# A change to a kernel

A Trainium2 kernel in raw Bass. Each change is traced through the code before it is run; then its result is given, and at the end why.

## The inputs

From the reference program:

~~~python
D_MODEL = 1024
BATCH = 1
SEQ = 1024
DEPTH = 2
DEC_BATCH = 1
DEC_SEQ = 32
PAST_LEN = 512
CHUNK = 64
QBLOCK = 128
N_A = DEPTH // 2
N_B = DEPTH - N_A
H_A = 8
DK_A = D_MODEL // (2 * H_A)
DV_A = D_MODEL // H_A
QK_A = H_A * DK_A
V_A = H_A * DV_A
IN_A = 2 * QK_A + 2 * V_A + 2 * H_A
H_B = 8
HD_B = D_MODEL // (2 * H_B)
K_B = H_B * 2 * HD_B
V_B = H_B * 2 * HD_B
Q_B = H_B * 2 * HD_B
D_FF = 4 * D_MODEL
EPS = 1e-6
NEG_INF = -1e30
kernel_name = 'yoco_mlstm_diffattn_stream_step'
_drawn_inputs = setup_inputs
def setup_inputs(seed: int = 0) -> dict:
    key = jax.random.key(seed)
    ks = jax.random.split(key, 32)
    def nrm(k, shape, scale):
        return jax.random.normal(k, shape, jnp.float32) * scale
    return {
        'x_prompt': nrm(ks[0], (BATCH, SEQ, D_MODEL), 1.0),
        'x_sample': nrm(ks[1], (DEC_BATCH, DEC_SEQ, D_MODEL), 1.0),
        'cache_k': nrm(ks[2], (DEC_BATCH, PAST_LEN, H_B, 2, HD_B), 1.0),
        'cache_v': nrm(ks[3], (DEC_BATCH, PAST_LEN, H_B, 2 * HD_B), 1.0),
        'state_c': nrm(ks[4], (N_A, DEC_BATCH, H_A, DK_A, DV_A), 0.5),
        'state_n': nrm(ks[5], (N_A, DEC_BATCH, H_A, DK_A), 0.5),
        'state_m': nrm(ks[6], (N_A, DEC_BATCH, H_A), 1.0),
        'w_in_a': nrm(ks[7], (N_A, D_MODEL, IN_A), D_MODEL ** -0.5),
        'b_i_a': nrm(ks[8], (N_A, H_A), 0.1),
        'b_f_a': 3.0 + nrm(ks[9], (N_A, H_A), 0.5),
        'g_h_a': 1.0 + nrm(ks[10], (N_A, V_A), 0.02),
        'w_out_a': nrm(ks[11], (N_A, V_A, D_MODEL), V_A ** -0.5),
        'g_kv': 1.0 + nrm(ks[12], (D_MODEL,), 0.02),
        'w_kv': nrm(ks[13], (D_MODEL, K_B + V_B), D_MODEL ** -0.5),
        'w_q_b': nrm(ks[14], (N_B, D_MODEL, Q_B), D_MODEL ** -0.5),
        'lambda_q1': nrm(ks[15], (N_B, HD_B), 0.1),
        'lambda_k1': nrm(ks[16], (N_B, HD_B), 0.1),
        'lambda_q2': nrm(ks[17], (N_B, HD_B), 0.1),
        'lambda_k2': nrm(ks[18], (N_B, HD_B), 0.1),
        'g_sub_b': 1.0 + nrm(ks[19], (N_B, V_B), 0.02),
        'w_o_b': nrm(ks[20], (N_B, V_B, D_MODEL), V_B ** -0.5),
        'g_mix_pre': 1.0 + nrm(ks[21], (DEPTH, D_MODEL), 0.02),
        'g_mix_post': 1.0 + nrm(ks[22], (DEPTH, D_MODEL), 0.02),
        'g_ffn_pre': 1.0 + nrm(ks[23], (DEPTH, D_MODEL), 0.02),
        'g_ffn_post': 1.0 + nrm(ks[24], (DEPTH, D_MODEL), 0.02),
        'w_up': nrm(ks[25], (DEPTH, D_MODEL, D_FF), D_MODEL ** -0.5),
        'w_down': nrm(ks[26], (DEPTH, D_FF, D_MODEL), D_FF ** -0.5),
    }
def setup_inputs(seed=0):
    import zlib
    import numpy as np
    out = dict(_drawn_inputs(seed))
    spreads = {}
    factors = {'g_h_a': 3.607,
     'g_kv': 2.857,
     'lambda_k2': 3.9,
     'g_sub_b': 5.544,
     'g_mix_post': 2.903,
     'g_ffn_pre': 3.21,
     'g_ffn_post': 3.373}
    for name, (base, spread) in spreads.items():
        noise = np.random.default_rng([zlib.crc32(name.encode()), seed]).standard_normal(out[name].shape)
        drawn = base * np.exp(spread * noise) if base else spread * noise
        out[name] = __import__('jax').numpy.asarray(drawn.astype(out[name].dtype))
    for name, factor in factors.items():
        out[name] = (out[name] * factor).astype(out[name].dtype)
    return out
~~~

## The kernel

This version passes the check below. Parts that the changes do not touch are left out, as marked.

~~~python
from contextlib import ExitStack
import math
import concourse.bass as bass
from concourse import mybir
F32 = mybir.dt.float32
F32R = mybir.dt.float32r
ALU = mybir.AluOpType
ACT = mybir.ActivationFunctionType
AX = mybir.AxisListType.X
P = 128
D = 1024
KB = D // P
SEQ, DEC = 1024, 32
T = SEQ + DEC
NG = 3
G = T // NG
PAST = 512
H = 8
DK, DV = 64, 128
LC = 128
NT = SEQ // P
NCH = NT + 1
NPAIR = H // 2
DFF = 4 * D
FFG = DFF // 512
EPS = 1e-6
NEG = -1e30
LAM_INIT = 0.8 - 0.6 * math.exp(-0.3)
ATT_SCALE = 64 ** -0.5
K_SCALE = DK ** -0.5
SCOL = SEQ + PAST
NKEY = SCOL + DEC
# ... lines 33 to 37 left out
U_WO = U_Q + KB
# ... lines 39 to 43 left out
G_Q = G_KV + NG * N_KV
G_WO = G_Q + NG * KB
G_MLP1 = G_WO + NG * KB
RING = 6
# ... lines 48 to 50 left out
def stream_step(nc, x_prompt, x_sample, cache_k, cache_v, state_c, state_n, state_m, w_in, b_i, b_f, g_h, w_out,
# ... lines 52 to 54 left out
    with ExitStack() as ctx:
        def sb(name, shape, dt=F32, scope=ctx):
            return scope.enter_context(nc.sbuf_tensor(name, shape, dt))
        sems = {}
        def sem(name):
            if name not in sems:
                sems[name] = ctx.enter_context(nc.semaphore(name))
            return sems[name]
        X = sb("X", [P, KB, T])
        XH = sb("XH", [P, KB, T], F32R)
        XL = sb("XL", [P, KB, T], F32R)
        WR = sb("WR", [P, 2, D])
        WH = sb("WH", [P, 2, D], F32R)
        WL = sb("WL", [P, 2, D], F32R)
        RB = sb("RB", [P, T])
        STG = sb("STG", [P, 2, T])
        SQ = sb("SQ", [P, T])
        TV = sb("TV", [P, 3, NCH])
        ident = sb("ident", [P, P])
        ones = sb("ones", [P, 1])
        GN = sb("GN", [P, len(GAINS) * KB])
        lam = sb("lam", [P, 8])
        half = sb("half", [P, NCH])
        mean_eps = sb("mean_eps", [P, 2])
# ... lines 79 to 102 stand in the diff
        rows = Y
        XG = Y[:, :, :].rearrange("p k t -> p (k t)")[:, 0:2 * D].rearrange("p (j b t) -> p j b t", j=2, b=KB)
        with ExitStack() as sc:
            HH = sb("HH", [P, 4, T], F32R, sc)
# ... lines 107 to 111 left out
        with ExitStack() as sc:
            WG = sb("WG", [P, KB, 16], F32, sc)
            WGH = sb("WGH", [P, KB, 40], F32R, sc)
            WGL = sb("WGL", [P, KB, 40], F32R, sc)
# ... lines 116 to 118 left out
            XT = sb("XT", [P, 4, D], F32, sc)
        with ExitStack() as sc:
            CH = sb("CH", [P, 2, 16, LC], F32, sc)
# ... lines 122 to 136 left out
        PS = ctx.enter_context(nc.psum_tensor("PS", [P, 8, 512], F32))
        def gcol(name, k):
            j = GAINS.index(name) * KB
            return GN[:, j + k:j + k + 1] if isinstance(k, int) else GN[:, bass.ds(k + j, 1)]
        def grp(g):
            return slice(g * G, (g + 1) * G)
# ... lines 143 to 155 left out
        class Chunk:
# ... lines 157 to 163 left out
            def number(self, c):
                return MS[self.f, self.par, c, :]
        FILL0 = U_PROJ + 17
        TPT = 2 * (NT + 1)
        class Tile:
            def __init__(self, q, m):
# ... lines 170 to 176 stand in the diff
                self.q0, self.k0 = (SEQ, SEQ) if s else (self.i * P, 0)
                self.blocks = [(b, P if b < 4 or not s else DEC) for b in range(-(-self.keys // P))]
                self.v0 = NT if s else 0
                self.f = slice(0, self.L)
                self.sample = s
            def bank(self, m, c):
                return 2 * m + (self.i % 2 if self.i < 4 else c // 512)
            def score(self, m):
# ... lines 185 to 205 stand in the diff
        SUMS = {"b0y": 24, "b0x": 31, "b1y": 55, "b1x": 62, "b2y": 86, "b2x": 93, "b3y": 117}
        POOL_Y = 6
        RAW_PAIR = {"b0": 0, "b2": 1}
        BOUNDS = {n: i for i, n in enumerate(["b0", "b1", "b2", "b3"])}
        @block.sync
        def _(sp):
# ... lines 212 to 264 left out
        def _(pe):
            mm_done, bank_free, w_lo = sem("mm_done"), sem("bank_free"), sem("w_lo")
            def three(out, lh, ll, rh, rl, start, stop):
                pe.matmul(out, lh, rh, start=start, stop=False)
                pe.matmul(out, lh, rl, start=False, stop=False)
                return pe.matmul(out, ll, rh, start=False, stop=stop)
            def unit(s, w_count, g0):
                pe.wait_ge(w_lo, w_count)
                for g in range(NG):
                    bank = PS[:, 3 * s + g, 0:G]
                    pe.wait_ge(bank_free, g0 + (g + 1))
                    for k in range(KB):
                        ws = slice(k * P, k * P + P)
                        mm = three(bank, WH[:, s, ws], WL[:, s, ws], XH[:, k, grp(g)], XL[:, k, grp(g)],
                                   k == 0, k == KB - 1)
                    mm.then_inc(mm_done, 1)
            def dense(u0, g0, n=KB):
# ... lines 282 to 288 stand in the diff
                    pe.wait_ge(sem("x_lo"), KB * SPLITS[split] + k + 1)
                    ws = slice(k * P, k * P + P)
                    for s in range(n):
                        for g in range(NG):
                            mm = three(PS[:, 3 * s + g, 0:G], WH[:, s, ws], WL[:, s, ws], XH[:, k, grp(g)],
# ... lines 294 to 299 stand in the diff
                    L = P if t < NT else DEC
                    mm = pe.matmul(PS[0:L, 7, t:t + 1], SQ[:, t * P:t * P + L], ones[:, :], start=True, stop=True)
                mm.then_inc(sem("tok_sum"), 1)
            def spread_rms(name):
                n = NORMS[name]
                pe.wait_ge(sem("tok_pow"), n + 1)
                for t in range(NCH):
                    L = P if t < NT else DEC
                    if t == NT:
                        pe.wait_ge(sem("rb"), 3 * n + 1)
                    mm = pe.matmul(PS[:, 6 + t // 4 % 2, (t % 4) * P:(t % 4) * P + L],
# ... lines 311 to 315 left out
            pe.wait_ge(sem("ident"), 2)
# ... lines 317 to 486 left out
            first_pair(U_Q, G_Q, "n2", 1)
            def att_scores(t, first):
                for m in range(2):
                    r = slice(64 * m, 64 * m + 64)
# ... lines 491 to 555 stand in the diff
                for k in range((i0 % 24) // 3, (i0 % 24) // 3 + 4):
                    ws = slice(k * P, k * P + P)
                    mm = three(PS[:, 7, 0:G], WH[:, s, ws], WL[:, s, ws], XH[:, k, grp(g)], XL[:, k, grp(g)],
                               k == 0, k == KB - 1)
                if i0 % 24 == 12:
                    mm.then_inc(mm_done, 1)
            def att_cache(q, t):
                pe.wait_ge(sem("ck_in"), 32 * q + (16 * t.hp + 16))
                pe.wait_ge(bank_free, 6 * q + (RING + G_Q + 3 * (t.hp + 1)))
                for b in range(4):
# ... lines 566 to 594 stand in the diff
            boundary("b3", None, None)
            pe.wait_ge(sem("x_new"), KB * 4)
            for t in range(NCH):
                L = P if t < NT else DEC
# ... lines 599 to 601 left out
                for b in range(KB):
                    mm = pe.transpose(PS[0:L, 2 * (t % 4) + b // 4, (b % 4) * P:(b % 4) * P + P],
# ... lines 604 to 606 left out
        def _(act):
            mm_done, bank_free, w_hi = sem("mm_done"), sem("bank_free"), sem("w_hi")
# ... lines 609 to 772 left out
                act.activation(XH[:, k, :], Y[:, k, :], ACT.Copy).then_inc(sem("x_hi"), 1)
# ... lines 774 to 799 left out
                        act.activation(XH[:, k, :], X[:, k, :], ACT.Copy, scale=gcol(pre, k)).then_inc(sem("x_hi"), 1)
# ... lines 801 to 863 left out
            def queries_in(blocks):
                for k in blocks:
                    act.activation(XH[:, k, :], X[:, k, :], ACT.Copy, scale=gcol("mix_pre1", k)).then_inc(sem("x_hi"), 1)
# ... lines 867 to 871 left out
                act.wait_ge(sem(f"kv_st{s}"), 32 * 8)
            for a in range(2):
# ... lines 874 to 998 stand in the diff
            boundary("b3", None, None, None)
            for t in range(NCH):
                act.wait_ge(sem("y_turned"), t + 1)
                act.activation(y_half(t, 0), PS[0:P if t < NT else DEC, 2 * (t % 4), :], ACT.Copy).then_inc(sem("y_out_a"), 1)
        @block.vector
        def _(dve):
            mm_done, bank_free, w_hi, w_lo = sem("mm_done"), sem("bank_free"), sem("w_hi"), sem("w_lo")
            def split_lo(s, u1):
                dve.wait_ge(w_hi, u1)
                dve.tensor_tensor(WL[:, s, :], WR[:, s, :], WH[:, s, :].bitcast(F32), ALU.subtract).then_inc(w_lo, 1)
# ... lines 1009 to 1011 left out
            def token_rms(name):
                n = NORMS[name]
                if name != "n0":
                    dve.wait_ge(sem("tok_sum"), n)
                    dve.tensor_copy(TV[:, 0, 0:NT], PS[:, 7, 0:NT])
                    dve.tensor_copy(TV[0:DEC, 0, NT:NCH], PS[0:DEC, 7, NT:NCH]).then_inc(sem("tok_var"), 1)
                else:
                    dve.wait_ge(sem("x_sumsq"), NCH)
                    dve.sem_inc(sem("tok_var"), 1)
                dve.wait_ge(sem("tok_var"), 2 * n + 1)
                dve.tensor_scalar(TV[:, 1, :], TV[:, 0, :], 1.0 / D, EPS, ALU.mult, ALU.add).then_inc(sem("tok_var"), 1)
            def x_lo(k, gain, name):
                dve.wait_ge(sem("x_hi"), KB * SPLITS[name] + k + 1)
                if gain is None:
# ... lines 1026 to 1032 stand in the diff
            dve.memset(half[:, :], -0.5)
            dve.memset(mean_eps[:, 0:1], 1.0 / P)
            dve.memset(mean_eps[:, 1:2], EPS)
            dve.memset(ones[:, :], 1.0)
            dve.sem_inc(bank_free, RING)
            dve.sem_inc(sem("x_cp_d"), 2)
# ... lines 1039 to 1074 left out
                ins.then_inc(sem("lam"), 1)
                dve.wait_ge(sem("lam"), link[0])
# ... lines 1077 to 1364 left out
            for k in range(KB):
                x_lo(k, "mix_pre1", "n2")
# ... lines 1367 to 1456 stand in the diff
            boundary("b2", "mix_post1", "ffn_pre1", U_MLP1, G_MLP1)
            mlp(1, U_MLP1, G_MLP1)
            boundary("b3", "ffn_post1", None)
            for t in range(NCH):
                dve.wait_ge(sem("y_turned"), t + 1)
                dve.tensor_copy(y_half(t, 1), PS[0:P if t < NT else DEC, 2 * (t % 4) + 1, :]).then_inc(sem("y_out_d"), 1)
        @block.gpsimd
        def _(pool):
# ... lines 1465 to 1467 left out
            pool.memset(ident[:, :], 0.0).then_inc(sem("ident"), 1)
            pool.wait_ge(sem("ident"), 1)
            pool.affine_select(out=ident[:, :], in_=ident[:, :], compare_op=ALU.not_equal, fill=1.0, base=0,
                               pattern=[[-1, P]], channel_multiplier=1).then_inc(sem("ident"), 1)
# ... lines 1472 to 1506 left out
            def mlp(l, g0):
                def group(j, first=False):
                    for n in range(12):
                        if first and n < 6:
                            pool.wait_ge(sem("raw_scaled"), 6 * l + n + 1)
                        else:
                            pool.wait_ge(sem("bank_free"), RING + 36 * j + (g0 + n + 1))
# ... lines 1514 to 1518 left out
            boundary("b0", 0)
            mlp(0, G_MLP0)
# ... lines 1521 to 1554 stand in the diff
_INS = ['x_prompt', 'x_sample', 'cache_k', 'cache_v', 'state_c', 'state_n', 'state_m', 'w_in_a', 'b_i_a', 'b_f_a',
        'g_h_a', 'w_out_a', 'g_kv', 'w_kv', 'w_q_b', 'lambda_q1', 'lambda_k1', 'lambda_q2', 'lambda_k2', 'g_sub_b',
        'w_o_b', 'g_mix_pre', 'g_mix_post', 'g_ffn_pre', 'g_ffn_post', 'w_up', 'w_down']
_OUTS = [(1, SEQ, D), (1, DEC, D), (1, 1, H, DK, DV), (1, 1, H, DK), (1, 1, H), (1, SEQ, H, 2, 64), (1, SEQ, H, 128),
         (1, 1, H, DK, DV), (1, 1, H, DK), (1, 1, H), (1, DEC, H, 2, 64), (1, DEC, H, 128)]
def kernel(**inputs):
# ... lines 1561 to 1566 left out
    for name in _INS:
        a = _np.ascontiguousarray(inputs[name])
        arrays[f"in_{name}"] = a
        args.append(nc.dram_tensor(f"in_{name}", a.shape, _mybir.dt.from_np(a.dtype), kind="ExternalInput").ap())
    for i, shape in enumerate(_OUTS):
        args.append(nc.dram_tensor(f"out_{i}", shape, _mybir.dt.float32, kind="ExternalOutput").ap())
# ... lines 1573 to 1578 left out
~~~

## The check

Each version is built for the chip and then run in the instruction-level simulator with its race detector on. The run must end, and the outputs must be finite and agree with the reference within bounds. A version can fail by a data race, a semaphore race, a deadlock, NaN or inf, wrong values, a read of memory that it has not written, or a refusal by the build. The simulator fills memory that was never written with NaN and refuses most reads of bytes that still belong to an earlier tile. The race detector takes semaphore waits and drains, with what follows from them, as order. Queue order serves between TensorE's matmuls and transposes, except in the row-tile case below; on another engine it does not order a compute instruction's write after an earlier compute instruction's read, whatever the distance. It also counts as data races, when nothing orders them, two engines on one PSUM bank and 32-partition quadrant, reads included; two matmuls from different row tiles of one tiling mode into one bank and quadrant; and two Pool instructions in which different Q7 cores both read or both write the same 16 partitions, the cores being counted from each operand's start partition. A wait on an engine's compute instruction covers its earlier compute instructions. Most reads of SBUF or PSUM bytes last written under another tensor's name are refused, padding included.

## Change 1, to the kernel above

~~~diff
--- before.py
+++ after.py
@@ -79,24 +79,21 @@
         bg = sb("bg", [H, 4])
         MP = sb("MP", [H, NCH])
         with ExitStack() as sc:
-            VR = sb("VR", [P, 13, P], F32, sc)
+            KK = sb("KK", [P, 2, NKEY], F32, sc)
+            VV = sb("VV", [P, 2, 13, P], F32, sc)
+            QQ = sb("QQ", [P, 2, T], F32, sc)
             CK = sb("CK", [P, 4, P], F32, sc)
-            KH = sb("KH", [P, NKEY], F32R, sc)
-            KL = sb("KL", [P, NKEY], F32R, sc)
-            QH = sb("QH", [P, 2, T], F32R, sc)
-            QL = sb("QL", [P, 2, T], F32R, sc)
-            VH = sb("VH", [P, 13, P], F32R, sc)
-            VL = sb("VL", [P, 13, P], F32R, sc)
-            P0 = sb("P0", [P, 2, D], F32, sc)
-            P1 = sb("P1", [P, D], F32, sc)
-            TH = sb("TH", [P, 2, KB, P], F32R, sc)
-            TL = sb("TL", [P, 2, KB, P], F32R, sc)
-            OC = sb("OC", [P, 2, P], F32, sc)
-            ON = sb("ON", [P, 2, P], F32, sc)
-            AS = sb("AS", [P, 6, 16], F32, sc)
-            MA = sb("MA", [P, P], F32R, sc)
-            MB = sb("MB", [P, P], F32R, sc)
-        QR, KR, OTS = STG[:, 0, :], STG[:, 1, :], SQ[:, :]
+            P0 = sb("P0", [P, 3, D], F32, sc)
+            P1 = sb("P1", [P, 2, D], F32, sc)
+            TT = sb("TT", [P, 2, KB, P], F32, sc)
+            OC = sb("OC", [P, 2, NCH, P], F32, sc)
+            SQS = sb("SQS", [P, NCH, P], F32, sc)
+            AS = sb("AS", [P, 6, 4], F32, sc)
+            SM = sb("SM", [P, 2, 2, NCH], F32, sc)
+            HS = sb("HS", [P, 4, NCH], F32, sc)
+            MA = sb("MA", [P, P], F32, sc)
+            MB = sb("MB", [P, P], F32, sc)
+        OTS, OTL = SQ[:, :], STG[:, 0, :]
         with ExitStack() as sc:
             OT = sb("OT", [P, 2, NCH, P], F32, sc)
         Y = sb("Y", [P, KB, T])
@@ -170,7 +167,7 @@
                 self.hp, self.i = (m % TPT) // (NT + 1), m % (NT + 1)
                 self.n = TPT * q + m
                 self.h = 2 * q + m // (NT + 1)
-                self.par, self.slot = m % 2, m % 6
+                self.par, self.third, self.slot = m % 2, m % 3, m % 6
                 s = self.i == NT
                 self.L = DEC if s else P
                 self.keys = PAST + DEC if s else (self.i + 1) * P
@@ -185,21 +182,28 @@
                 if self.keys <= 512:
                     return PS[self.f, self.bank(m, 0), 0:self.keys]
                 return PS[self.f, 2 * m:2 * m + 2, :].rearrange("p a b -> p (a b)")[:, 0:self.keys]
-            def turned(self, T4):
+            def turned(self):
                 out = []
                 for b in range(0, len(self.blocks), 4):
                     w = min(4, len(self.blocks) - b)
                     if self.sample and b == 4:
-                        out.append((PS[0:DEC, 5, 0:self.L], T4[0:DEC, self.par, 4, self.f]))
+                        out.append((PS[0:DEC, 5, 0:self.L], TT[0:DEC, self.par, 4, self.f]))
                     else:
                         out.append((PS[:, 4 + b // 4, 0:w * self.L].rearrange("p (t q) -> p t q", t=w),
-                                    T4[:, self.par, b:b + w, self.f]))
+                                    TT[:, self.par, b:b + w, self.f]))
                 return out
             def number(self, c, w=1):
                 return AS[self.f, self.slot, c:c + w]
+            def total(self, m):
+                return SM[self.f, self.hp, m, self.i:self.i + 1]
+            def first_map(self):
+                return P0[self.f, self.third, 0:self.keys]
+            def second_map(self):
+                return P1[self.f, self.par, 0:self.keys]
         FILL = (2, 3, 4, 5, 6, 7)
         TAKE = (4, 6, 8)
-        SPLIT = (5, 7, 8)
+        OUT_ROUND = (6, 7, 8)
+        ATT_SET = 8
         PH = {n: i + 1 for i, n in enumerate(PHASES)}
         NORMS = {n: i for i, n in enumerate(["n0", "b0y", "b0x", "b1y", "b1x", "b2y", "b2x", "b3y"])}
         SPLITS = {n: i for i, n in enumerate(["h", "b0", "b1", "n2", "wo", "b2"])}
@@ -282,7 +286,7 @@
                 with pe.Fori(1, n // 2) as i:
                     for s in range(2):
                         unit(s, 2 * i + (u0 + s + 1), 6 * i + (g0 + 3 * s))
-            def first_pair(u0, g0, split, n=2):
+            def first_pair(u0, g0, split, n=2, behind=None):
                 pe.wait_ge(w_lo, u0 + n)
                 pe.wait_ge(bank_free, g0 + RING)
                 for k in range(KB):
@@ -294,6 +298,8 @@
                                        XL[:, k, grp(g)], k == 0, k == KB - 1)
                             if k == KB - 1:
                                 mm.then_inc(mm_done, 1)
+                    if behind is not None:
+                        behind(k)
             def token_sums(name):
                 pe.wait_ge(sem("sq_sum"), SUMS[name])
                 for t in range(NCH):
@@ -491,65 +497,62 @@
                     back = 1 if t.i in (0, 4, 5, 6, 7, 8) else 2
                     if not (first and t.i < back and t.hp == 0):
                         pe.wait_ge(sem("a_exp"), 2 * t.n + (m + 1 - 2 * back))
-                    if first and t.hp == 0 and m == 0:
-                        pe.wait_ge(sem("q_lo"), (t.q0 + t.L - 1) // G + 1)
-                    elif t.i == 0 and m == 0:
-                        pe.wait_ge(sem("q_lo"), 3 * t.h + 3)
                     if t.i == 0 and m == 0:
-                        pe.wait_ge(sem("k_lo"), t.h + 1)
+                        pe.wait_ge(bank_free, 3 * t.h + (RING + G_Q + 3))
+                        pe.wait_ge(sem(f"k_in{t.hp}"), 16 * t.h + (32 - 16 * t.hp))
                     if t.sample:
                         if m == 0:
-                            pe.wait_ge(sem("kc_lo"), t.h + 1)
+                            pe.wait_ge(sem("kc_in"), t.h + 1)
                         pe.sem_inc(sem("sample_step"), 1)
+                    q = QQ[r, t.hp, t.q0:t.q0 + t.L]
                     for c in range(0, t.keys, 512):
                         w = min(512, t.keys - c)
-                        out = PS[t.f, t.bank(m, c), 0:w]
-                        kh, kl = KH[r, t.k0 + c:t.k0 + c + w], KL[r, t.k0 + c:t.k0 + c + w]
-                        qs = slice(t.q0, t.q0 + t.L)
-                        pe.matmul(out, QH[r, t.hp, qs], kh, start=True, stop=False)
-                        if not t.sample and c + w == t.keys:
-                            pe.matmul(PS[t.f, t.bank(m, c), w - P:w], MA[r, :], MB[r, :], start=False, stop=False,
-                                      skip_group_check=True)
-                        pe.matmul(out, QH[r, t.hp, qs], kl, start=False, stop=False)
-                        mm = pe.matmul(out, QL[r, t.hp, qs], kh, start=False, stop=True)
+                        masked = not t.sample and c + w == t.keys
+                        mm = pe.matmul(PS[t.f, t.bank(m, c), 0:w], q, KK[r, t.hp, t.k0 + c:t.k0 + c + w],
+                                       start=True, stop=not masked, skip_group_check=True)
+                        if masked:
+                            mm = pe.matmul(PS[t.f, t.bank(m, c), w - P:w], MA[r, :], MB[r, :], start=False, stop=True,
+                                           skip_group_check=True)
                     mm.then_inc(sem("a_scores"), 1)
             def att_turn(t):
-                pe.wait_ge(sem("a_tlo"), t.n)
+                pe.wait_ge(sem("a_t"), t.n)
                 pe.wait_ge(sem("a_comb"), t.n + 1)
                 if t.sample:
                     pe.sem_inc(sem("sample_step"), 1)
                 for b, K in t.blocks:
                     mm = pe.transpose(PS[0:K, 4 + b // 4, (b % 4) * t.L:(b % 4 + 1) * t.L],
-                                      P0[t.f, t.par, b * P:b * P + K], ident[t.f, t.f])
+                                      P0[t.f, t.third, b * P:b * P + K], ident[t.f, t.f])
                 mm.then_inc(sem("a_turned"), 1)
             def att_values(t, first):
-                pe.wait_ge(sem("a_tlo"), t.n + 1)
-                if not first:
-                    pe.wait_ge(sem("a_otc"), t.n - 1)
-                elif t.n >= 1:
+                pe.wait_ge(sem("a_t"), t.n + 1)
+                if not (first and t.n < 1):
                     pe.wait_ge(sem("a_oc"), t.n)
                 if t.i == 0:
-                    pe.wait_ge(sem("v_lo"), t.h + 1)
+                    pe.wait_ge(sem(f"v_in{t.hp}"), 24 * t.h + (48 - 24 * t.hp))
                 if t.sample:
-                    pe.wait_ge(sem("vc_lo"), t.h + 1)
                     pe.sem_inc(sem("sample_step"), 1)
                 for b, K in t.blocks:
-                    k = slice(0, K)
-                    mm = three(PS[t.f, 6, 0:P], TH[k, t.par, b, t.f], TL[k, t.par, b, t.f], VH[k, t.v0 + b, :],
-                               VL[k, t.v0 + b, :], b == 0, b == len(t.blocks) - 1)
+                    mm = pe.matmul(PS[t.f, 6, 0:P], TT[0:K, t.par, b, t.f], VV[0:K, t.hp, t.v0 + b, :],
+                                   start=b == 0, stop=b == len(t.blocks) - 1)
                 mm.then_inc(sem("a_out"), 1)
-            def att_out(t, end):
-                pe.wait_ge(sem("a_oc"), t.n + (1 if end else 2))
-                pe.wait_ge(sem("a_on"), t.n + 1)
-                if t.sample:
+            def att_out(h, hp, r, taken):
+                pe.wait_ge(sem("a_oc"), taken)
+                pe.wait_ge(sem("a_on"), h + 1)
+                pe.wait_ge(sem("a_otc"), 3 * h + r)
+                if r == 2:
                     pe.sem_inc(sem("sample_step"), 1)
-                pe.transpose(PS[:, 6, P:P + t.L], ON[t.f, t.par, :], ident[t.f, t.f]).then_inc(sem("a_oT"), 1)
+                for j in range(4 * r, min(4 * r + 4, NCH)):
+                    L = P if j < NT else DEC
+                    c = (j % 4) * P
+                    mm = pe.transpose(PS[:, 6, c:c + L], OC[0:L, hp, j, :], ident[0:L, 0:L])
+                mm.then_inc(sem("a_oT"), 1)
             def att_fill(q, t):
                 s = (t.hp + 1) % 2
                 i0 = 12 * FILL.index(t.i)
                 g = i0 // 24
                 unit0 = G_Q + 3 * (t.hp + 1)
                 if i0 == 0:
+                    pe.wait_ge(sem("kc_in"), t.h + 1)
                     pe.wait_ge(w_lo, 2 * q + (U_Q + t.hp + 2))
                 if i0 % 24 == 0:
                     pe.wait_ge(bank_free, 6 * q + (RING + unit0 + g))
@@ -566,29 +569,32 @@
                     mm = pe.transpose(PS[:, 7, b * P:b * P + P], CK[:, b, :], ident[:, :])
                 mm.then_inc(sem("a_ckT"), 1)
             def att_turn_of_loop(q, first=False, last=False):
-                for m in range(TPT + (4 if last else 0)):
+                for m in range(TPT + (3 if last else 0)):
                     t = Tile(q, m)
-                    fill = m < TPT and t.i in FILL and not (last and t.hp == 1)
                     if m < TPT:
                         att_scores(t, first)
-                    if m - 1 < TPT and not (first and m < 1):
-                        att_turn(Tile(q, m - 1))
-                    if not (first and m < 4):
-                        att_out(Tile(q, m - 4), m - 4 == TPT - 1)
+                    if m - 2 < TPT and not (first and m < 2):
+                        att_turn(Tile(q, m - 2))
+                    if m < TPT and t.i in OUT_ROUND and not (first and t.hp == 0):
+                        att_out(t.h - 1, 1 - t.hp, OUT_ROUND.index(t.i), t.n - 3)
                     if m < TPT and t.i == 0:
                         att_cache(q, t)
-                    if fill:
-                        if t.i == 1:
-                            pe.wait_ge(sem("kc_lo"), t.h + 1)
+                    if m < TPT and t.i in FILL and not (last and t.hp == 1):
                         att_fill(q, t)
-                    if m - 2 < TPT and not (first and m < 2):
-                        att_values(Tile(q, m - 2), first and m < 4)
-            pe.wait_ge(sem("mask_r"), 1)
+                    if not (first and m < 3):
+                        o = Tile(q, m - 3)
+                        if m < TPT and t.i in OUT_ROUND and not (first and t.hp == 0):
+                            pe.wait_ge(sem("a_otc"), 3 * t.h + (OUT_ROUND.index(t.i) - 2))
+                        att_values(o, first)
+            pe.wait_ge(sem("att_set"), ATT_SET)
             att_turn_of_loop(0, first=True)
             with pe.Fori(1, NPAIR - 1) as q:
                 att_turn_of_loop(q)
             att_turn_of_loop(NPAIR - 1, last=True)
-            first_pair(U_WO, G_WO, "wo")
+            def out_behind(k):
+                if 3 <= k < 6:
+                    att_out(H - 1, 1, k - 3, TPT * NPAIR)
+            first_pair(U_WO, G_WO, "wo", 2, out_behind)
             dense(U_WO, G_WO)
             boundary("b2", U_MLP1, G_MLP1)
             mlp(1, U_MLP1, G_MLP1)
@@ -874,125 +880,98 @@
                 act.activation(lam[:, 2 + a:3 + a], lam[:, a:a + 1], ACT.Exp).then_inc(sem("lam_exp"), 1)
             ck = cache_k[0].rearrange("(t p) h a d -> h p t (a d)", p=P)
             cv = cache_v[0].rearrange("(t p) h d -> h p t d", p=P)
-            def load_k(h):
-                act.dma_start(KR, kT_s[h]).then_inc(sem("k_in"), 16)
+            def load_k(h, s):
+                act.dma_start(KK[:, s, 0:SEQ], kT_s[h][:, 0:SEQ]).then_inc(sem(f"k_in{s}"), 16)
+                act.dma_start(KK[:, s, SCOL:NKEY], kT_s[h][:, SEQ:T]).then_inc(sem(f"k_in{s}"), 16)
             def load_ck(h):
                 act.dma_start(CK[:, :, :], ck[h]).then_inc(sem("ck_in"), 16)
-            def load_v(h):
-                act.dma_start(VR[:, 0:NT, :], vp[h]).then_inc(sem("v_in"), 16)
-                act.dma_start(VR[:, NT:NT + 4, :], cv[h]).then_inc(sem("vc_in"), 16)
-                act.dma_start(VR[0:DEC, NT + 4, :], vs[h]).then_inc(sem("vs_in"), 16)
-            def split_k(h1, a_scores):
-                act.wait_ge(sem("k_in"), 16 * h1)
-                if a_scores is not None:
-                    act.wait_ge(sem("a_scores"), a_scores)
-                act.activation(KH[:, 0:SEQ], KR[:, 0:SEQ], ACT.Copy).then_inc(sem("k_hi"), 1)
-            def split_q(h, s, g):
-                act.wait_ge(bank_free, 3 * h + (RING + G_Q + g + 1))
-                act.activation(QH[:, s, grp(g)], QR[:, grp(g)], ACT.Copy).then_inc(sem("q_hi"), 1)
+            def load_v(h, s):
+                act.dma_start(VV[:, s, 0:NT, :], vp[h]).then_inc(sem(f"v_in{s}"), 16)
+                act.dma_start(VV[:, s, NT:NT + 4, :], cv[h]).then_inc(sem(f"v_in{s}"), 16)
+                act.dma_start(VV[0:DEC, s, NT + 4, :], vs[h]).then_inc(sem(f"v_in{s}"), 16)
             def att_extras(q, t, first, last):
                 h, more = t.h, not (last and t.hp == 1)
                 if t.i == 0:
                     act.wait_ge(sem("a_ckT"), h + 1)
-                    act.wait_ge(sem("a_scores"), 2 * t.n)
-                    act.activation(KH[:, SCOL:NKEY], KR[:, SEQ:T], ACT.Copy)
-                    act.activation(KH[:, SEQ:SCOL], PS[:, 7, :], ACT.Copy).then_inc(sem("kc_hi"), 1)
+                    act.activation(KK[:, t.hp, SEQ:SCOL], PS[:, 7, :], ACT.Copy).then_inc(sem("kc_in"), 1)
                     split_hi(t.hp, q + (U_Q // 2 + 1), 6 * q + (G_Q + 3 * (t.hp + 1)))
-                if t.i == 1:
-                    act.wait_ge(sem("v_in"), 16 * h + 16)
+                if t.i == 2 and more:
+                    load_k(h + 1, 1 - t.hp)
+                    load_ck(h + 1)
+                if t.i == 4 and more:
                     if not (first and t.hp == 0):
-                        act.wait_ge(sem("a_out"), t.n - 2)
-                    act.activation(VH[:, 0:NT, :], VR[:, 0:NT, :], ACT.Copy).then_inc(sem("v_hi"), 1)
-                if t.i == 2 and more:
-                    act.wait_ge(sem("kc_lo"), h + 1)
-                    load_k(h + 1)
-                    load_ck(h + 1)
-                if t.i == 3:
-                    act.wait_ge(sem("vc_in"), 16 * h + 16)
-                    act.wait_ge(sem("vs_in"), 16 * h + 16)
-                    if not (first and t.hp == 0):
-                        act.wait_ge(sem("a_out"), t.n - 3)
-                    act.activation(VH[:, NT:NT + 4, :], VR[:, NT:NT + 4, :], ACT.Copy)
-                    act.activation(VH[0:DEC, NT + 4, :], VR[0:DEC, NT + 4, :], ACT.Copy).then_inc(sem("vc_hi"), 1)
-                if t.i == 5 and more:
-                    act.wait_ge(sem("v_lo"), h + 1)
-                    act.wait_ge(sem("vc_lo"), h + 1)
-                    load_v(h + 1)
-                if t.i == 8 and more:
-                    split_k(h + 2, 2 * t.n)
-                if t.i in SPLIT and more:
-                    split_q(h + 1, (t.hp + 1) % 2, SPLIT.index(t.i))
+                        act.wait_ge(sem("a_out"), t.n - 4)
+                    load_v(h + 1, 1 - t.hp)
+                if t.i == 3 and not (first and t.hp == 0):
+                    att_square(h - 1, 1 - t.hp)
                 if not more:
-                    if 1 <= t.i < H:
+                    if 1 <= t.i < H - 1:
                         k = t.i - 1
                         act.wait_ge(sem(f"o_in{k % 2}"), 16 * (k // 2 + 1))
                         act.activation(XH[:, k, :], STG[:, k % 2, :], ACT.Copy, scale=gcol("sub", k))\
                             .then_inc(sem("x_hi"), 1)
-                    if t.i < H - 1:
+                    if t.i < H - 2:
                         k = t.i
-                        act.wait_ge(sem("q_lo"), NG * H)
-                        act.wait_ge(sem("kc_lo"), H)
-                        act.wait_ge(sem("o_st"), 32 * (k + 1))
+                        act.wait_ge(sem("o_st"), 16 * (k + 1))
                         if k >= 2:
                             act.wait_ge(sem("x_lo"), KB * SPLITS["wo"] + k - 1)
                         act.dma_start(STG[:, k % 2, :], o_s[k]).then_inc(sem(f"o_in{k % 2}"), 16)
-            def att_sumsq(t):
-                act.wait_ge(sem("a_oc"), t.n + 1)
-                act.activation(ON[t.f, t.par, :], OC[t.f, t.par, :], ACT.Square, scale=t.number(6), accum_out=t.number(8))\
-                    .then_inc(sem("a_ss"), 1)
+            def att_square(h, hp):
+                act.wait_ge(sem("a_oc"), 9 * h + 9)
+                act.wait_ge(sem("a_ss"), h)
+                act.activation(SQS[:, :, :], OC[:, hp, :, :], ACT.Square).then_inc(sem("a_sq"), 1)
             def att_exp(t, m, first):
                 act.wait_ge(sem("a_max"), 2 * t.n + (m + 1))
-                if m == 0 and not (first and t.n < 2):
-                    act.wait_ge(sem("a_turned"), t.n - 1)
-                if m == 1:
-                    act.wait_ge(sem("a_comb"), t.n)
-                dst = P0[t.f, t.par, 0:t.keys] if m == 0 else P1[t.f, 0:t.keys]
-                act.activation(dst, t.score(m), ACT.Exp, bias=t.number(m),
-                               accum_out=t.number(4 + m)).then_inc(sem("a_exp"), 1)
-            def att_take_out(t, first, last):
-                if t.i == 0 and not (first and t.hp == 0):
-                    act.wait_ge(sem("o_st"), 32 * t.h)
-                act.wait_ge(sem("a_oT"), t.n + 1)
-                act.activation(OTS[:, t.q0:t.q0 + t.L], PS[:, 6, P:P + t.L], ACT.Copy)\
-                    .then_inc(sem("a_otc"), 1)
-                if t.i in (NT - 1, NT) and not (last and t.hp == 1):
-                    act.wait_ge(sem("a_otc"), t.n + 1)
-                    c = slice(0, SEQ) if t.i == NT - 1 else slice(SEQ, T)
-                    act.dma_start(o_s[t.h][:, c], OTS[:, c]).then_inc(sem("o_st"), 16)
-            def att_turned_hi(t, first):
+                if m == 0 and not (first and t.n < 3):
+                    act.wait_ge(sem("a_turned"), t.n - 2)
+                if m == 1 and not (first and t.n < 2):
+                    act.wait_ge(sem("a_comb"), t.n - 1)
+                act.activation(t.first_map() if m == 0 else t.second_map(), t.score(m), ACT.Exp, bias=t.number(m),
+                               accum_out=t.total(m)).then_inc(sem("a_exp"), 1)
+            def att_out(h, r, dst):
+                act.wait_ge(sem("a_oT"), 3 * h + (r + 1))
+                c = slice(512 * r, min(512 * r + 512, T))
+                act.activation(dst[:, c], PS[:, 6, 0:c.stop - c.start], ACT.Copy).then_inc(sem("a_otc"), 1)
+            def att_turned(t, first):
                 act.wait_ge(sem("a_turned"), t.n + 1)
                 if not (first and t.n < 2):
                     act.wait_ge(sem("a_out"), t.n - 1)
-                for src, dst in t.turned(TH):
+                for src, dst in t.turned():
                     ins = act.activation(dst, src, ACT.Copy)
-                ins.then_inc(sem("a_thi"), 1)
-            load_k(0)
+                ins.then_inc(sem("a_t"), 1)
+            load_k(0, 0)
             load_ck(0)
-            load_v(0)
-            split_k(1, None)
-            for g in range(NG):
-                split_q(0, 0, g)
+            load_v(0, 0)
+            act.wait_ge(sem("att_set"), ATT_SET)
             def att_turn_of_loop(q, first=False, last=False):
-                for m in range(TPT + (4 if last else 0)):
+                for m in range(TPT + (2 if last else 0)):
                     t = Tile(q, m)
+                    if m - 2 < TPT and not (first and m < 2):
+                        att_turned(Tile(q, m - 2), first)
+                    out = m < TPT and t.i in OUT_ROUND and not (first and t.hp == 0)
+                    if out:
+                        if t.i == OUT_ROUND[0]:
+                            act.wait_ge(sem("o_st"), 16 * (t.h - 1))
+                        att_out(t.h - 1, OUT_ROUND.index(t.i), OTS)
                     if m < TPT:
                         att_exp(t, 0, first)
-                    if not (first and m < 4):
-                        att_take_out(Tile(q, m - 4), first, last and m >= 4)
-                    if m - 1 < TPT and not (first and m < 1):
-                        att_turned_hi(Tile(q, m - 1), first)
-                    if m < TPT:
                         att_exp(t, 1, first)
-                    if m - 3 < TPT and not (first and m < 3):
-                        att_sumsq(Tile(q, m - 3))
-                    if m < TPT:
                         att_extras(q, t, first, last)
+                    if out and t.i == OUT_ROUND[2] and not (last and t.hp == 1):
+                        act.wait_ge(sem("a_otc"), 3 * t.h)
+                        act.dma_start(o_s[t.h - 1], OTS).then_inc(sem("o_st"), 16)
             att_turn_of_loop(0, first=True)
             with act.Fori(1, NPAIR - 1) as q:
                 att_turn_of_loop(q)
             att_turn_of_loop(NPAIR - 1, last=True)
-            act.wait_ge(sem("a_otc"), TPT * NPAIR)
-            act.activation(XH[:, KB - 1, :], OTS, ACT.Copy, scale=gcol("sub", KB - 1)).then_inc(sem("x_hi"), 1)
+            act.wait_ge(sem("a_otc"), 3 * (H - 1))
+            act.activation(XH[:, KB - 2, :], OTS, ACT.Copy, scale=gcol("sub", KB - 2)).then_inc(sem("x_hi"), 1)
+            att_square(H - 1, 1)
+            act.wait_ge(sem("x_lo"), KB * SPLITS["wo"] + KB - 2)
+            for r in range(3):
+                att_out(H - 1, r, OTL)
+            act.wait_ge(sem("a_otc"), 3 * H)
+            act.activation(XH[:, KB - 1, :], OTL, ACT.Copy, scale=gcol("sub", KB - 1)).then_inc(sem("x_hi"), 1)
             dense_hi(G_WO, U_WO)
             boundary("b2", "ffn_pre1", U_MLP1, G_MLP1)
             mlp(1, U_MLP1, G_MLP1)
@@ -1026,7 +1005,7 @@
                     dve.tensor_tensor(XL[:, k, :], Y[:, k, :], XH[:, k, :].bitcast(F32), ALU.subtract)\
                         .then_inc(sem("x_lo"), 1)
                     return
-                src = X[:, k, :] if name != "wo" else STG[:, k % 2, :] if k < KB - 1 else OTS
+                src = X[:, k, :] if name != "wo" else STG[:, k % 2, :] if k < KB - 2 else OTS if k < KB - 1 else OTL
                 dve.scalar_tensor_tensor(XL[:, k, :], src, gcol(gain, k), XH[:, k, :].bitcast(F32),
                                          ALU.mult, ALU.subtract).then_inc(sem("x_lo"), 1)
             dve.memset(TV[:, :, :], 1.0)
@@ -1367,90 +1346,76 @@
             dve.wait_ge(sem("lam_exp"), 2)
             ln(dve.tensor_tensor(lam[:, 4:5], lam[:, 3:4], lam[:, 2:3], ALU.subtract))
             ln(dve.tensor_scalar(lam[:, 5:6], lam[:, 4:5], LAM_INIT, None, ALU.subtract))
-            dve.wait_ge(sem("mask_in"), 5)
-            dve.tensor_copy(MA[:, :], P0[:, 0, 0:P])
-            dve.tensor_copy(MB[:, :], P0[:, 0, P:2 * P]).then_inc(sem("mask_r"), 1)
-            def take_q(g, n, bank=None):
+            def take_q(g, n, s, bank):
                 dve.wait_ge(mm_done, n)
-                dve.scalar_tensor_tensor(QR[:, grp(g)], PS[:, 7 if bank is None else bank, 0:G], ATT_SCALE, RB[:, grp(g)],
+                dve.scalar_tensor_tensor(QQ[:, s, grp(g)], PS[:, bank, 0:G], ATT_SCALE, RB[:, grp(g)],
                                          ALU.mult, ALU.mult).then_inc(bank_free, 1)
-            def lower(o, a, hi):
-                return dve.tensor_tensor(o, a, hi.bitcast(F32), ALU.subtract)
-            def split_k(h1):
-                dve.wait_ge(sem("k_hi"), h1)
-                lower(KL[:, 0:SEQ], KR[:, 0:SEQ], KH[:, 0:SEQ]).then_inc(sem("k_lo"), 1)
-            def split_q(h, s, g):
-                dve.wait_ge(sem("q_hi"), 3 * h + (g + 1))
-                lower(QL[:, s, grp(g)], QR[:, grp(g)], QH[:, s, grp(g)]).then_inc(sem("q_lo"), 1)
-            split_k(1)
+            dve.wait_ge(sem("att_set"), ATT_SET)
             for g in range(NG):
-                take_q(g, G_Q + g + 1, g)
-            for g in range(NG):
-                split_q(0, 0, g)
-            def att_extras(q, t, last):
+                take_q(g, G_Q + g + 1, 0, g)
+            def att_extras(q, t, first, last):
                 h, more = t.h, not (last and t.hp == 1)
                 if t.i == 0:
-                    dve.wait_ge(sem("kc_hi"), h + 1)
-                    lower(KL[:, SCOL:NKEY], KR[:, SEQ:T], KH[:, SCOL:NKEY])
-                    lower(KL[:, SEQ:SCOL], PS[:, 7, :], KH[:, SEQ:SCOL]).then_inc(sem("kc_lo"), 1)
                     split_lo(t.hp, 2 * q + (U_Q + t.hp + 3))
-                if t.i == 1:
-                    dve.wait_ge(sem("v_hi"), h + 1)
-                    lower(VL[:, 0:NT, :], VR[:, 0:NT, :], VH[:, 0:NT, :]).then_inc(sem("v_lo"), 1)
-                if t.i == 8 and more:
-                    split_k(h + 2)
-                if t.i in SPLIT and more:
-                    split_q(h + 1, (t.hp + 1) % 2, SPLIT.index(t.i))
-                if not more and 1 <= t.i < H:
+                if t.i == 4 and not (first and t.hp == 0):
+                    att_variance(h - 1, 1 - t.hp)
+                if t.i == 5 and not (first and t.hp == 0):
+                    att_norm(h - 1, 1 - t.hp)
+                if not more and 1 <= t.i < H - 1:
                     x_lo(t.i - 1, "sub", "wo")
             def att_take(t):
                 dve.wait_ge(sem("a_out"), t.n + 1)
-                dve.tensor_copy(OC[t.f, t.par, :], PS[t.f, 6, 0:P]).then_inc(sem("a_oc"), 1)
+                dve.tensor_copy(OC[t.f, t.hp, t.i, :], PS[t.f, 6, 0:P]).then_inc(sem("a_oc"), 1)
+            def att_share(t):
+                dve.wait_ge(sem("a_exp"), 2 * t.n + 2)
+                dve.reciprocal(t.number(2), t.total(1)).then_inc(sem("a_r1"), 1)
+                dve.wait_ge(sem("a_r1"), t.n + 1)
+                dve.scalar_tensor_tensor(t.number(3), t.total(0), t.number(2), lam[t.f, 5:6], ALU.mult, ALU.mult)\
+                    .then_inc(sem("a_c"), 1)
             def att_combine(t):
-                dve.wait_ge(sem("a_exp"), 2 * t.n + 2)
-                dve.reciprocal(t.number(6, 2), t.number(4, 2)).then_inc(sem("a_c"), 1)
-                dve.wait_ge(sem("a_c"), 2 * t.n + 1)
-                dve.scalar_tensor_tensor(t.number(10), t.number(4), t.number(7), lam[t.f, 5:6], ALU.mult, ALU.mult)\
-                    .then_inc(sem("a_c"), 1)
-                dve.wait_ge(sem("a_c"), 2 * t.n + 2)
-                w = P0[t.f, t.par, 0:t.keys]
-                dve.scalar_tensor_tensor(w, P1[t.f, 0:t.keys], t.number(10), w, ALU.mult, ALU.add)\
+                dve.wait_ge(sem("a_c"), t.n + 1)
+                dve.scalar_tensor_tensor(t.first_map(), t.second_map(), t.number(3), t.first_map(), ALU.mult, ALU.add)\
                     .then_inc(sem("a_comb"), 1)
-            def att_turned_lo(t):
-                dve.wait_ge(sem("a_thi"), t.n + 1)
-                for (src, dst), (_, hi) in zip(t.turned(TL), t.turned(TH)):
-                    ins = lower(dst, src, hi)
-                ins.then_inc(sem("a_tlo"), 1)
-            def att_norm(t):
-                dve.wait_ge(sem("a_pow"), t.n + 1)
-                dve.tensor_scalar(ON[t.f, t.par, :], OC[t.f, t.par, :], t.number(14), t.number(6), ALU.mult, ALU.mult)\
-                    .then_inc(sem("a_on"), 1)
+            def att_variance(h, hp):
+                s0 = SM[:, hp, 0, :]
+                dve.scalar_tensor_tensor(HS[:, 1, :], s0, EPS, s0, ALU.mult, ALU.mult)
+                dve.wait_ge(sem("a_sq"), h + 1)
+                dve.reduce_sum(HS[:, 0, :], SQS[:, :, :], AX).then_inc(sem("a_ss"), 1)
+                dve.wait_ge(sem("a_ss"), h + 1)
+                dve.scalar_tensor_tensor(HS[:, 2, :], HS[:, 0, :], 1.0 / P, HS[:, 1, :], ALU.mult, ALU.add)\
+                    .then_inc(sem("a_var"), 1)
+            def att_norm(h, hp):
+                dve.wait_ge(sem("a_pow"), h + 1)
+                dve.tensor_tensor(OC[:, hp, :, :], OC[:, hp, :, :], HS[:, 3, :].unsqueeze(2).to_broadcast([P, NCH, P]),
+                                  ALU.mult).then_inc(sem("a_on"), 1)
             def att_max(t, m):
                 dve.wait_ge(sem("a_scores"), 2 * t.n + (m + 1))
                 dve.tensor_reduce(t.number(m), t.score(m), AX, ALU.max, negate=True).then_inc(sem("a_max"), 1)
             def att_turn_of_loop(q, first=False, last=False):
                 for m in range(TPT + (4 if last else 0)):
                     t = Tile(q, m)
-                    if m - 1 < TPT and not (first and m < 1):
-                        att_combine(Tile(q, m - 1))
-                    if m - 3 < TPT and not (first and m < 3):
-                        att_take(Tile(q, m - 3))
                     if not (first and m < 4):
-                        att_norm(Tile(q, m - 4))
+                        att_take(Tile(q, m - 4))
                     if m < TPT:
                         if t.i in TAKE and not (last and t.hp == 1):
                             g = TAKE.index(t.i)
-                            take_q(g, 6 * q + (G_Q + 3 * (t.hp + 1) + g + 1))
+                            take_q(g, 6 * q + (G_Q + 3 * (t.hp + 1) + g + 1), 1 - t.hp, 7)
                         att_max(t, 0)
+                    if m - 1 < TPT and not (first and m < 1):
+                        att_share(Tile(q, m - 1))
+                    if m < TPT:
                         att_max(t, 1)
                     if m - 1 < TPT and not (first and m < 1):
-                        att_turned_lo(Tile(q, m - 1))
+                        att_combine(Tile(q, m - 1))
                     if m < TPT:
-                        att_extras(q, t, last)
+                        att_extras(q, t, first, last)
             att_turn_of_loop(0, first=True)
             with dve.Fori(1, NPAIR - 1) as q:
                 att_turn_of_loop(q)
             att_turn_of_loop(NPAIR - 1, last=True)
+            x_lo(KB - 2, "sub", "wo")
+            att_variance(H - 1, 1)
+            att_norm(H - 1, 1)
             x_lo(KB - 1, "sub", "wo")
             dve.wait_ge(sem("x_lo"), KB * SPLITS["wo"] + KB)
             dense_y(U_WO, G_WO, 48)
@@ -1521,34 +1486,26 @@
             boundary("b1")
             pool.wait_ge(sem("kv_st0"), 32 * 8)
             pool.wait_ge(sem("kv_st1"), 32 * 8)
-            pool.memset(P0[:, 0, 0:2 * P], 0.0).then_inc(sem("mask_in"), 1)
-            pool.wait_ge(sem("mask_in"), 1)
+            pool.memset(MA[:, :], 0.0).then_inc(sem("att_set"), 1)
+            pool.memset(MB[:, :], 0.0).then_inc(sem("att_set"), 1)
+            pool.memset(SM[:, :, :, :], 1.0).then_inc(sem("att_set"), 1)
+            pool.memset(OC[:, :, NT, :], 0.0).then_inc(sem("att_set"), 1)
+            pool.wait_ge(sem("att_set"), 4)
             for r in (0, 64):
-                pool.memset(P0[r:r + 1, 0, 0:64], 1.0).then_inc(sem("mask_in"), 1)
-                pool.memset(P0[r:r + 1, 0, P + 64:2 * P], NEG).then_inc(sem("mask_in"), 1)
-            def att_turn_of_loop(q, first=False, last=False):
-                for m in range(TPT + (3 if last else 0)):
-                    t = Tile(q, m)
-                    if not (first and m < 3):
-                        o = Tile(q, m - 3)
-                        pool.wait_ge(sem("a_ss"), o.n + 1)
-                        pool.tensor_tensor(o.number(11), o.number(8), mean_eps[o.f, 0:1], ALU.mult)\
-                            .then_inc(sem("a_var"), 1)
-                        pool.wait_ge(sem("a_var"), 2 * o.n + 1)
-                        pool.tensor_tensor(o.number(13), o.number(11), mean_eps[o.f, 1:2], ALU.add)\
-                            .then_inc(sem("a_var"), 1)
-                        pool.wait_ge(sem("a_var"), 2 * o.n + 2)
-                        pool.tensor_tensor(o.number(14), o.number(13), half[o.f, 0:1], ALU.pow).then_inc(sem("a_pow"), 1)
-                    if m < TPT and t.i == 3:
-                        pool.wait_ge(sem("vc_hi"), t.h + 1)
-                        pool.tensor_tensor(VL[:, NT:NT + 4, :], VR[:, NT:NT + 4, :], VH[:, NT:NT + 4, :].bitcast(F32),
-                                           ALU.subtract)
-                        pool.tensor_tensor(VL[0:DEC, NT + 4, :], VR[0:DEC, NT + 4, :],
-                                           VH[0:DEC, NT + 4, :].bitcast(F32), ALU.subtract).then_inc(sem("vc_lo"), 1)
+                pool.memset(MA[r:r + 1, 0:64], 1.0).then_inc(sem("att_set"), 1)
+                pool.memset(MB[r:r + 1, 64:P], NEG).then_inc(sem("att_set"), 1)
+            def att_pow(h):
+                pool.wait_ge(sem("a_var"), h + 1)
+                pool.tensor_tensor(HS[:, 3, :], HS[:, 2, :], half[:, :], ALU.pow).then_inc(sem("a_pow"), 1)
+            def att_turn_of_loop(q, first=False):
+                for hp in range(2):
+                    if not (first and hp == 0):
+                        att_pow(2 * q + (hp - 1))
             att_turn_of_loop(0, first=True)
             with pool.Fori(1, NPAIR - 1) as q:
                 att_turn_of_loop(q)
-            att_turn_of_loop(NPAIR - 1, last=True)
+            att_turn_of_loop(NPAIR - 1)
+            att_pow(H - 1)
             boundary("b2", 1)
             mlp(1, G_MLP1)
             boundary("b3", None, False)
~~~

### Trace

1. Hunks in order.
- Buffers: F32 `KK`, `VV`, `QQ` with two head slots; three `P0` maps, two `P1`; `TT`, per-head `OC`, `SQS`, `SM`, `HS`; the hi/lo pairs go; `OTS` is `SQ`, `OTL` is `STG[:, 0, :]`.
- `Tile`: `third`, `total`, `first_map`, `second_map`; `OUT_ROUND`, `ATT_SET`.
- `first_pair`: a `behind(k)` hook.
- PE: plain fp32 scores, turns at m-2, values at m-3, four-tile output transposes in bank 6.
- ACT: loads straight to `KK`/`VV`, `att_square`, `att_out`, `att_turned`; stores `o_s` once per head; last two heads bypass DRAM.
- DVE: `x_lo` source, `take_q` into `QQ`, share/combine, per-head variance and norm.
- Pool: mask and fill memsets, one `pow` per head.

2. Space. New bytes: 12544+13312+8448+2048+12288+8192+8192+9216+4608+96+144+144+512+512 = 80256. The old scope: 6656+2048+12544+16896+13312+8192+4096+16384+2048+384+1024 = 83584. It shrinks, so space closes.

3. First writers over reused bytes. Do early writes hit live data from before? `KK` at the scope's base overlaps `Y`. ACT issues `load_k(0, 0)` after its `kv_st{s}` waits; Pool's memsets follow `pool.wait_ge(sem("kv_st0"), 32 * 8)` and its twin. DVE now writes `QQ` in this region, and `dve.wait_ge(sem("att_set"), ATT_SET)` stands before it. The increments are 4 memsets plus 2 per r, 8 in all, equal to `ATT_SET`; the inner wait for 4 orders the single-row writes after the full memsets. Closed.

4. Unwritten bytes. The sample has 32 rows, but `att_square` and `att_variance` take 128 in column 8. `OC[:, :, NT, :]` is set to 0 and `SM` to 1, so lower rows give EPS, whose power is finite. `VV[:, s, 12]` is read only on `0:DEC` by K=32. `KK` has columns 0–1023 and 1536–1567 from DMA and 1024–1535 from bank 7. Every read has a writer under its name.

5. Load counts. For h=2q+hp, `16 * t.h + (32 - 16 * t.hp)` is 32q+32, two DMAs for each of q+1 loads. `24 * t.h + (48 - 24 * t.hp)` is 48q+48, three DMAs each. Both are the full count, the condition the Trainium skill's DMA page sets for landed data. Is a slot refilled too soon? At h, i=2, `load_k` overwrites `KK[1-hp]`; ACT has already waited on `a_max` of this head, which needs scores behind all of head h-1. At i=4, `a_out >= t.n - 4` names tile n-5, the last of head h-1. Closed.

6. Scores. QQ of head h needs `bank_free` at RING+G_Q+3h+3: three takes at h=0, and the takes at rounds 4, 6, 8 afterwards. Tile 3 uses banks 1 and 3, tile 4 banks 0–3 and waits one tile back. The mask product now closes the group: the first matmul starts the bank and the second has `start=False`, so it adds on columns w-128 to w. The increment is on the last one. Row tiles 0 and 64 write banks 0–1 and 2–3, never the same. Closed.

7. Map rotation at middle tile n. `att_exp` m=0 reuses third n-3 after `a_turned >= n-2`, which is tile n-3. m=1 reuses the parity of n-2 after `a_comb >= n-1`, which is tile n-2. `att_turned(n-2)` overwrites `TT` of n-4 after `a_out >= n-3`. PE turning n-2 waits `a_t >= n-2`, so banks 4–5 of n-3 are drained. 18 is divisible by 2, 3 and 6, so negative m wraps consistently. `TT` and both maps close.

8. Deadlock in a round? PE: scores(n), turn(n-2), which needs DVE's combine in round n-1; values(n-3), which needs ACT's copy in round n-1. ACT: turned(n-2) from PE's same round, then exp from DVE's max. DVE: take(n-4) from PE's round n-1, max, share(n-1), max, combine. All edges point back or forward within the round. In an output round, PE transposes first, ACT copies before its exp, and PE's values wait for that copy; no cycle.

9. Bank 6, now shared by outputs 0–127 and transposes 0–511. At round n PE waits `a_oc >= n-3`: tile n-4 is the last value issued. Then values wait `3 * t.h + (index - 2)`; for h=1, r=0 that is 1, exactly ACT's first copy. The next transpose waits for the following take. DVE and ACT therefore never meet in the bank.

10. Head chain, head 0 finishing during head 1. ACT squares at i=3 on `a_oc >= 9`; tile 8 is n-4 at n=12, taken in that round. DVE computes mean square plus EPS·s0², Pool the power, DVE scales `OC` at i=5, PE transposes at 6. The output was left unnormalized by s0, so `o/sqrt(mean(o²)+EPS·s0²)` is the same normalization; `s0/s1` times the negative lambda scales the second map. `HS` reads wait on `a_ss`, `a_pow` or `a_var`. `HS[:, 1]` is rewritten only after the preceding `a_pow` wait. `SQS` is rewritten after `a_ss >= h`. Same-engine read-after-write, which the Trainium skill's Vector page warns about, always has a semaphore here: `a_r1`, `a_c`, `a_ss`. Closed.

11. Bank 7. ACT reads it for `kc_in`; `att_fill` waits `kc_in` at its first unit, i=2. Removing DVE's lower-half read also removes that reader, and the next `att_cache` waits the third take. Closed.

12. Output store. OTS is rewritten at round 6 of head h after `o_st >= 16(h-1)`, all earlier stores. Round 8 stores after `a_otc >= 3h`. Heads 0–5 give 96, and k=5 waits 96.

13. Tail. PE runs to m=20, ACT 19, DVE 21: last values 17, last turn 17, last take 17. XH[6] comes from OTS after `a_otc >= 21`; OTL replaces STG slot 0 only after x_lo index 5, past index 4. PE's first pair consumes k=0–5, transposing head 7 behind k=3, 4, 5; k=6 needs OTS, k=7 needs OTL, whose copies need those transposes. Is there a circle? DVE does x_lo(6), variance, norm before x_lo(7); ACT's square precedes its wait for six x_lo. None. Banks 0–5 belong to the pair, 6 to the outputs.

14. Left-out lines: the sync block and boundaries may name a changed semaphore (`a_*`, `o_st`, `k_in*`), which cannot be seen. Operands shown are legal: fp32 matmuls, Pool on SBUF only, VectorE with one PSUM input.

15. Every count followed agrees with its increments. The riskiest new access is the four-tile transpose over all of bank 6 amid values; `pe.wait_ge(sem("a_oc"), taken)` and the `a_otc` wait before `att_values` close it. The forecast is a pass, with the unseen waiters as the remaining risk.

Verdict before the run: it passes the check (chance of passing: 85 in 100).

### Result

The version passed the check. It also gave the right result on a Trainium2 chip.

## Why change 1 passed

A near version was refused by the build:

~~~text
ValueError: I-13640: Engine Pool is invalid for TensorScalarPtr instruction. Must be DVE. A scalar_tensor_tensor runs only on the Vector engine (DVE), and the compiler refuses the program. Use nc.vector.scalar_tensor_tensor
  line 1419, in stream_step: @block.gpsimd
  line 1502, in _: att_turn_of_loop(0, first=True)
  line 1501, in att_turn_of_loop: att_combine(Tile(q, m - 1))
  line 1493, in att_combine: pool.scalar_tensor_tensor(t.first_map(), t.second_map(), t.number(3), t.first_map(), ALU.mult, ALU.add)\
~~~

From that version to this one (the hunks that bear on the fault; one other is left out):

~~~diff
--- before.py
+++ after.py
@@ -1371,4 +1373,8 @@
                 dve.scalar_tensor_tensor(t.number(3), t.total(0), t.number(2), lam[t.f, 5:6], ALU.mult, ALU.mult)\
                     .then_inc(sem("a_c"), 1)
+            def att_combine(t):
+                dve.wait_ge(sem("a_c"), t.n + 1)
+                dve.scalar_tensor_tensor(t.first_map(), t.second_map(), t.number(3), t.first_map(), ALU.mult, ALU.add)\
+                    .then_inc(sem("a_comb"), 1)
             def att_variance(h, hp):
                 s0 = SM[:, hp, 0, :]
@@ -1400,4 +1406,7 @@
                     if m < TPT:
                         att_max(t, 1)
+                    if m - 1 < TPT and not (first and m < 1):
+                        att_combine(Tile(q, m - 1))
+                    if m < TPT:
                         att_extras(q, t, first, last)
             att_turn_of_loop(0, first=True)
@@ -1489,19 +1498,12 @@
                 pool.wait_ge(sem("a_var"), h + 1)
                 pool.tensor_tensor(HS[:, 3, :], HS[:, 2, :], half[:, :], ALU.pow).then_inc(sem("a_pow"), 1)
-            def att_combine(t):
-                pool.wait_ge(sem("a_c"), t.n + 1)
-                pool.scalar_tensor_tensor(t.first_map(), t.second_map(), t.number(3), t.first_map(), ALU.mult, ALU.add)\
-                    .then_inc(sem("a_comb"), 1)
-            def att_turn_of_loop(q, first=False, last=False):
-                for m in range(TPT + (1 if last else 0)):
-                    t = Tile(q, m)
-                    if m < TPT and t.i == 5 and not (first and t.hp == 0):
-                        att_pow(t.h - 1)
-                    if not (first and m < 1):
-                        att_combine(Tile(q, m - 1))
+            def att_turn_of_loop(q, first=False):
+                for hp in range(2):
+                    if not (first and hp == 0):
+                        att_pow(2 * q + (hp - 1))
             att_turn_of_loop(0, first=True)
             with pool.Fori(1, NPAIR - 1) as q:
                 att_turn_of_loop(q)
-            att_turn_of_loop(NPAIR - 1, last=True)
+            att_turn_of_loop(NPAIR - 1)
             att_pow(H - 1)
             boundary("b2", 1)
~~~

The riskiest line is the in-place combine, `dve.scalar_tensor_tensor(t.first_map(), t.second_map(), t.number(3), t.first_map(), ALU.mult, ALU.add)`. It holds because it is issued on DVE. The deciding rule comes from the build message: `scalar_tensor_tensor` "runs only on the Vector engine (DVE)".

The near version issued the same operation as `pool.scalar_tensor_tensor`. The message names that call inside `att_combine`, from Pool's `att_turn_of_loop`. Both maps and `t.number(3)` lie in SBUF, so the ban on Pool in PSUM was not the cause; the engine was. Pool now keeps only `pool.tensor_tensor(..., ALU.pow)` and memsets here.

The move keeps the order. DVE combines tile n-1 in round n after `dve.wait_ge(sem("a_c"), t.n + 1)`, and `a_comb` releases PE's turn in round n+1 and ACT's second map two tiles later.

The other hunk is not printed. The line offsets show that it adds two lines ahead of the printed ones, which would fit `if r == 2:` with its `pe.sem_inc(sem("sample_step"), 1)`. The printed PE code before the change raised it five times a head: two scores, turn, values, out. This version again gives five; without that call it would give four. What four would do is not run, since the build stopped first.

The trace in hindsight. The forecast was right. Steps 7 to 10 decided it: map rotation, round order, bank 6 and the per-head chain all recount. Step 14 is thin: its test "Pool on SBUF only" would also let the refused Pool combine through, because that call touches only SBUF; the engine of `scalar_tensor_tensor` was not tested by name. No step recounted `sample_step`, which stays at five a head. Step 14 left open the waits in left-out lines; the pass and the right result on the chip settle that doubt for this version.

To carry over. When a change moves work between engines, check that each operation exists on its new engine as well as that its memory is reachable: here `scalar_tensor_tensor` is refused on Pool even with all operands in SBUF. When a helper is rewritten, recount bare `sem_inc` calls per head.
